# Attention output schedule on the tensor engine: probability-times-value products, their signals and their place in the step loop

A Trainium2 kernel in raw Bass, reviewed for correctness before it was run.

## The reference

~~~python
import jax, jax.numpy as jnp
from jax import lax
import numpy as np
D_MODEL = 1024
BATCH = 1
SEQ = 1024
DEPTH = 1
CHUNK = 64
N_LEFT_CHUNKS = 8
BAND_CHUNKS = N_LEFT_CHUNKS + 1
BAND = BAND_CHUNKS * CHUNK
LEFT_PAD = N_LEFT_CHUNKS * CHUNK
MIX_WIDTH = D_MODEL
CONV_WIDTH = MIX_WIDTH // 2
ATTN_WIDTH = MIX_WIDTH - CONV_WIDTH
HEAD_DIM = 64
N_HEADS = ATTN_WIDTH // HEAD_DIM
CONV_GROUPS = 8
CONV_K = 3
REL_CLIP = 128
D_FF = -(-8 * D_MODEL // (3 * 256)) * 256
PROJ_WIDTH = 3 * CONV_WIDTH + 3 * ATTN_WIDTH
EPS = 1e-6
NEG_INF = -1e30
kernel_name = "hybrid_shortconv_chunkattn_sandwich_trunk"
def rms_norm(x, g):
    xf = x.astype(jnp.float32)
    y = xf * lax.rsqrt(jnp.mean(xf * xf, axis=-1, keepdims=True) + EPS)
    return (y * g.astype(jnp.float32)).astype(x.dtype)
def group_rms_norm(y, g, n_groups):
    b, s, w = y.shape
    yf = y.astype(jnp.float32).reshape(b, s, n_groups, w // n_groups)
    yf = yf * lax.rsqrt(jnp.mean(yf * yf, axis=-1, keepdims=True) + EPS)
    return (yf.reshape(b, s, w) * g.astype(jnp.float32)).astype(y.dtype)
def short_gated_conv(h, b_gate, c_gate, w_conv):
    s = h.shape[1]
    u = c_gate * h
    up = jnp.pad(u, ((0, 0), (CONV_K - 1, 0), (0, 0)))
    out = up[:, 0:s] * w_conv[:, 0]
    for k in range(1, CONV_K):
        out = out + up[:, k:k + s] * w_conv[:, k]
    return b_gate * out
def chunked_band_attention(q, k, v, rel_bias):
    b, s, _ = q.shape
    nc = s // CHUNK
    qc = q.reshape(b, nc, CHUNK, N_HEADS, HEAD_DIM) * (HEAD_DIM ** -0.5)
    kp = jnp.pad(k, ((0, 0), (LEFT_PAD, 0), (0, 0))).reshape(b, nc + N_LEFT_CHUNKS, CHUNK, N_HEADS, HEAD_DIM)
    vp = jnp.pad(v, ((0, 0), (LEFT_PAD, 0), (0, 0))).reshape(b, nc + N_LEFT_CHUNKS, CHUNK, N_HEADS, HEAD_DIM)
    kb = jnp.concatenate([kp[:, o:o + nc] for o in range(BAND_CHUNKS)], axis=2)
    vb = jnp.concatenate([vp[:, o:o + nc] for o in range(BAND_CHUNKS)], axis=2)
    scores = jnp.einsum('bcqhd,bckhd->bhcqk', qc, kb).astype(jnp.float32)
    qi = jnp.arange(CHUNK)[:, None]
    kj = jnp.arange(BAND)[None, :]
    rel_idx = jnp.clip(qi - kj + LEFT_PAD, -REL_CLIP, REL_CLIP) + REL_CLIP
    bias = rel_bias.astype(jnp.float32)[:, rel_idx]
    key_pos = jnp.arange(nc)[:, None] * CHUNK - LEFT_PAD + jnp.arange(BAND)[None, :]
    valid = key_pos >= 0
    scores = jnp.where(valid[None, None, :, None, :], scores + bias[None, :, None], NEG_INF)
    p = jax.nn.softmax(scores, axis=-1).astype(v.dtype)
    o = jnp.einsum('bhcqk,bckhd->bcqhd', p, vb)
    return o.reshape(b, s, ATTN_WIDTH)
def setup_inputs(seed: int = 0) -> dict:
    key = jax.random.key(seed)
    ks = jax.random.split(key, 14)
    f32 = jnp.float32
    def gain(k, n):
        return 1.0 + 0.1 * jax.random.normal(k, (DEPTH, n), f32)
    return {
        "x": jax.random.normal(ks[0], (BATCH, SEQ, D_MODEL), f32),
        "w_in": jax.random.normal(ks[1], (DEPTH, D_MODEL, PROJ_WIDTH), f32) * D_MODEL ** -0.5,
        "w_conv": jax.random.normal(ks[2], (DEPTH, CONV_WIDTH, CONV_K), f32) * CONV_K ** -0.5,
        "rel_bias": 0.5 * jax.random.normal(ks[3], (DEPTH, N_HEADS, 2 * REL_CLIP + 1), f32),
        "g_conv_out": gain(ks[4], CONV_WIDTH),
        "g_attn_out": gain(ks[5], ATTN_WIDTH),
        "w_out": jax.random.normal(ks[6], (DEPTH, MIX_WIDTH, D_MODEL), f32) * MIX_WIDTH ** -0.5,
        "g_pre_mix": gain(ks[7], D_MODEL),
        "g_post_mix": gain(ks[8], D_MODEL),
        "g_pre_ffn": gain(ks[9], D_MODEL),
        "g_post_ffn": gain(ks[10], D_MODEL),
        "w_ffn_in": jax.random.normal(ks[11], (DEPTH, D_MODEL, 2 * D_FF), f32) * D_MODEL ** -0.5,
        "w_ffn_out": jax.random.normal(ks[12], (DEPTH, D_FF, D_MODEL), f32) * D_FF ** -0.5,
    }
def reference(x, w_in, w_conv, rel_bias, g_conv_out, g_attn_out, w_out,
              g_pre_mix, g_post_mix, g_pre_ffn, g_post_ffn, w_ffn_in, w_ffn_out):
    for l in range(DEPTH):
        h = rms_norm(x, g_pre_mix[l])
        proj = jnp.einsum('bsd,dp->bsp', h, w_in[l])
        hc, bg, cg, q, k, v = jnp.split(proj, 6, axis=-1)
        y_conv = short_gated_conv(hc, bg, cg, w_conv[l])
        y_attn = chunked_band_attention(q, k, v, rel_bias[l])
        y = jnp.concatenate([group_rms_norm(y_conv, g_conv_out[l], CONV_GROUPS),
                             group_rms_norm(y_attn, g_attn_out[l], N_HEADS)], axis=-1)
        y = jnp.einsum('bsm,md->bsd', y, w_out[l])
        x = x + rms_norm(y, g_post_mix[l])
        h = rms_norm(x, g_pre_ffn[l])
        gate, up = jnp.split(jnp.einsum('bsd,df->bsf', h, w_ffn_in[l]), 2, axis=-1)
        f = jnp.einsum('bsf,fd->bsd', jax.nn.silu(gate) * up, w_ffn_out[l])
        x = x + rms_norm(f, g_post_ffn[l])
    return x
_drawn_inputs = setup_inputs
def setup_inputs(seed=0):
    import zlib
    import numpy as np
    out = dict(_drawn_inputs(seed))
    spreads = {}
    factors = {}
    for name, (base, spread) in spreads.items():
        noise = np.random.default_rng([zlib.crc32(name.encode()), seed]).standard_normal(out[name].shape)
        drawn = base * np.exp(spread * noise) if base else spread * noise
        out[name] = __import__('jax').numpy.asarray(drawn.astype(out[name].dtype))
    for name, factor in factors.items():
        out[name] = (out[name] * factor).astype(out[name].dtype)
    return out
~~~

## The kernel before

This version passed the check below.

Parts that the change does not touch are left out, as marked.

~~~python
from contextlib import ExitStack, contextmanager
import concourse.bass as bass
from concourse import mybir
F32 = mybir.dt.float32
F32R = mybir.dt.float32r
I32 = mybir.dt.int32
ALU = mybir.AluOpType
ACT = mybir.ActivationFunctionType
P = 128
EPS = 1e-6
NEG = -1e30
class Chain:
    def __init__(self, engine, sem):
        self.engine, self.sem, self.count, self.base = engine, sem, 0, 0
    def __call__(self, instruction):
        instruction.then_inc(self.sem, 1)
        self.count += 1
        self.engine.wait_ge(self.sem, self.base + self.count)
    @contextmanager
    def loop(self, i, rounds, per_round):
        before = self.count
        self.base = i * per_round
# ... lines 23 to 26 left out
def trunk_layer(nc, x, w_in, w_conv, rel_bias, g_conv_out, g_attn_out, w_out, g_pre_mix, g_post_mix,
                g_pre_ffn, g_post_ffn, w_ffn_in, w_ffn_out, out):
    _, SEQ, D = x.shape
    _, CONV, TAPS = w_conv.shape
    _, HEADS, REL = rel_bias.shape
    ATTN = g_attn_out.shape[1]
    FF = w_ffn_out.shape[1]
    HD = ATTN // HEADS
    CLIP = (REL - 1) // 2
    CHUNK = 64
    LEFT = 8 * CHUNK
    NT = SEQ // P
    KT = D // P
    PAIRS = HEADS // 2
    UNITS = 2 * NT
    BAND = LEFT + P
    STEPS = NT + 1
    HALF = SEQ // 2
    NF = FF // P
    assert CONV // P == PAIRS and NT == 8 and KT == 8 and HD == 64 and D == SEQ == 1024 and NF == 22
    OUT0 = 2 * PAIRS
    PASSES = [(0, 1, 2), (3, 4, 5), (6, 7)]
    ROWS = [0, 1, 2, 4, 5, 6, 7, 3] + [3, 7, 6, 5, 0, 1, 2, 4] + [4, 2, 1, 0, 3, 7, 6, 5]
    LOAD = list(range(8)) + [7, 6, 5, 4] + list(range(8, 12)) + [11, 10, 9, 8] + list(range(12, 16))
    AGAIN = 8
    FIN0 = OUT0 + max(LOAD) + 1
    NOUT = len(PASSES) * KT
    OPS = 7
    PLAIN = 2
    ROUNDS = NF - PLAIN
    OP0 = FIN0 + 2 * PLAIN
    W0 = OP0 + OPS * ROUNDS
    FRONT = 6
    RAW0 = FRONT + FIN0 // 2 + PLAIN
    FRONT_ORDER = [(0, 6, 3, 1, 2, 4, 5)] + [tuple(range(OPS))] * (FRONT - 1)
    SPLIT_ORDER = FRONT_ORDER[:FRONT - 1] + [(0, 1, 2, 3, 4, 6, 5)]
    LAST_PLACES = (7, 0, 1, 2, 3, None, 5)
    NP = NF // 2
    CHUNKS = OPS * NP
    RING = 6
    SLOTS = 12
    LEAD = 9
    BY_TILE = 8
# ... lines 70 to 74 left out
    x2_d = nc.dram_tensor("x2_scratch", [SEQ, D], F32, kind="Internal").ap()
    a_d = nc.dram_tensor("act_scratch", [CHUNKS * P, 512], F32, kind="Internal").ap()
    t_d = nc.dram_tensor("weight_scratch", [4 * NP * P, 512], F32, kind="Internal").ap()
    v_d = nc.dram_tensor("value_scratch", [NT * P, 512], F32, kind="Internal").ap()
    y_d = nc.dram_tensor("conv_scratch", [(PAIRS - 1) * P, SEQ], F32, kind="Internal").ap()
    ERW = BAND + P - 1
    ext_row_d = nc.dram_tensor("bias_row_scratch", [HEADS, ERW], F32, kind="Internal").ap()
    ext_d = nc.dram_tensor("bias_scratch", [HEADS, P, ERW], F32, kind="Internal").ap()
    ctx = ExitStack()
    with ctx:
        def sb(name, shape, dt=F32):
            return ctx.enter_context(nc.sbuf_tensor(name, shape, dt))
        def sem(name):
            return ctx.enter_context(nc.semaphore(name))
        hT = sb("hT", [P, 2, KT, SEQ], F32R)
        with nc.sbuf_tensor("ws_plain", [P, 4, 2, D], F32) as ws_plain:
# ... lines 91 to 93 left out
        with nc.sbuf_tensor("arena", [P, NF * SEQ], F32) as arena:
# ... lines 95 to 116 left out
        gate = sb("gate", [P, 1])
        sq_junk = sb("sq_junk", [P, HD])
        psum = ctx.enter_context(nc.psum_tensor("psum", [P, 4 * 1024], F32))
        PP = [psum[:, n * 1024:(n + 1) * 1024] for n in range(4)]
# ... lines 121 to 123 left out
        BIAS = 8
        QN, KN = 13, 14
        V_ROWS = (3, 15, 7, 18)
        CV, CU, CR = 19, 20, 21
        X0 = 12
        STAGED = ((12, 0), (12, 512), (13, 0), (16, 0), (16, 512), (17, 0), (17, 512), (18, 0))
        CONV_ROWS = (18, 17, 16, CV)
# ... lines 131 to 143 left out
        def v_weights(part, k):
            return ws[:, k // 2, part, k % 2 * 512:(k % 2 + 1) * 512]
        def v_tile(i, at=0, width=512):
            return row(V_ROWS[i // 2], width, i % 2 * 512 + at)
        def v_bank(i):
            return PP[3][:, (i + 1) % 2 * HALF:((i + 1) % 2 + 1) * HALF]
        YS, XS, ODD = (16, 19, 12), (13, 14, 17, 18), 21
        EVEN = [row(20), row(15), row(20), o_raw[:, :, :].rearrange("p i c -> p (i c)")]
        XE = [row(20), misc[:, 0:SEQ]] * 2
        XO = [row(21), misc[:, SEQ:2 * SEQ]] * 2
        GPM, GPF = [misc[:, n * SEQ:(n + 1) * SEQ] for n in range(2)]
# ... lines 155 to 189 left out
        BANK = [psum[:, n * 512:(n + 1) * 512] for n in range(4)]
# ... lines 191 to 250 left out
        def first_a(c):
            both = ws[:, 3, c, :]
            return both[:, 0:3 * P], both[:, 512:512 + 3 * P]
        def a_at(c, tile):
            if c < 2:
                return [part[:, tile * P:(tile + 1) * P] for part in first_a(c)]
            return [hT[:, part, ROWS[c], tile * P:(tile + 1) * P] for part in range(2)]
        x_landed = [sem(f"x_landed{n}") for n in range(NT)]
        g_landed = sem("g_landed")
# ... lines 260 to 302 left out
        pT_dve = sem("pT_dve")
        o_psum = sem("o_psum")
        o_copied = sem("o_copied")
        o_back = sem("o_back")
        o_sq = sem("o_sq")
        o_ready = sem("o_ready")
        tile_free = sem("tile_free")
        conv_sq = sem("conv_sq")
        conv_factors = sem("conv_factors")
# ... lines 312 to 377 left out
        block = ctx.enter_context(nc.Block())
        def keys(u):
            i = u // 2
            first = max(0, i - LEFT // P)
            return first, (i - first + 1) * P
        OUT_AT = 256
        def scores_at(u):
            if keys(u)[1] == BAND:
                return 128
            return u // 2 % 2 * 512
# ... lines 388 to 391 left out
        def unit(t, u):
            return t * UNITS + u
        def tile(t, i):
            return t * NT + i
        LAST = PAIRS - 1
        AHEAD = 3
        FILLS = [[1] + [2] * 7 + [1]] * LAST + [[1] + [2] * 4 + [1] * 4]
        def pieces_ahead(t, s):
            return AHEAD + sum(map(sum, FILLS[:t])) + sum(FILLS[t][:s])
        def half_bank():
            return PP[3][:, HALF:SEQ]
        def pT_of(t, i):
            if i % 2 == 0:
                return turned[:, 2:4, :]
# ... lines 406 to 417 left out
        OT_BANKS = psum[:, 2560:3584]
        @block.sync
        def _(sp):
# ... lines 421 to 429 left out
            X_AFTER = {9: 4, 10: 5, 11: 6, 14: 7}
            o_hc, o_bg, o_cg, o_q, o_k, o_v = [CONV * n for n in range(6)]
            def load_front(n, slot):
                at = [(o_hc + t * P, o_cg + t * P) for t in range(3)] + [(o_bg, o_bg + P), (o_bg + 2 * P, o_hc + 3 * P),
                                                                       (o_q, o_k)]
                sp.dma_start(raw[:, slot, :].rearrange("p (k n) -> p k n", k=KT), win_d[:, :, at[n][slot]:at[n][slot] + P]
                             ).then_inc(raw_landed[slot], 16)
            def store_v(first, n, done):
                sp.wait_ge(v_copied, first + n)
                r, at = STAGED[first]
                sp.dma_start(v_d[first * P:(first + n) * P, :].rearrange("(e p) c -> p e c", p=P),
                             row(r, 512 * n, at).rearrange("p (e c) -> p e c", c=512)).then_inc(done, 16)
            def store_conv(t):
# ... lines 443 to 484 left out
            for g in range(OUT0, FIN0):
# ... lines 486 to 488 left out
                if g == OUT0 + 4:
                    sp.wait_ge(o_psum, PAIRS * NT)
                    sp.dma_start(GPM, g_post_mix[0].partition_broadcast(P)).then_inc(g_landed, 16)
                if g == OUT0 + 6:
# ... lines 493 to 542 left out
        def _(pool):
# ... lines 544 to 549 left out
            pool.wait_ge(consts_made, 3)
            nc.gpsimd.memset(group[0:HD, 0:1], 1.0).then_inc(consts_made, 1)
            pool.wait_ge(consts_made, 4)
            nc.gpsimd.memset(group[HD:P, 1:2], 1.0).then_inc(consts_made, 1)
            pool.wait_ge(consts_made, 5)
            chain = Chain(pool, pool_seq)
# ... lines 556 to 599 left out
            b3 = bias.rearrange("p (h b) -> p h b", h=HEADS)
            for n, (first, end) in enumerate(heads):
                pool.dma_start(b3[:, first:end, :], bass.AP(ext_d.tensor, first * P * ERW + P - 1,
                                                            [[ERW - 1, P], [P * ERW, end - first], [1, BAND]])
                               ).then_inc(bias_landed[n], 16)
            for n, (first, end) in enumerate(heads):
                pool.wait_ge(bias_landed[n], 16)
                nc.gpsimd.memset(b3[0:CHUNK, first:end, BAND - CHUNK:BAND], NEG).then_inc(bias_ready, 1)
                nc.gpsimd.memset(b3[CHUNK:P, first:end, 0:CHUNK], NEG).then_inc(bias_ready, 1)
            for t in range(PAIRS):
                o_norm_factors(t)
# ... lines 611 to 613 left out
                factors_to(factors[:, i:i + 1], var_pool[:, :], 1, done, value)
            def y_factor(i):
                pool.wait_ge(row_sq, NT + i + 1)
                norm_factor(i, ssq[:, 8:16], yrs, row_rs, NT + i + 1)
            def x2_factor(i):
                pool.wait_ge(x2_sq, i + 1)
                norm_factor(i, ssq[:, 16:24], x2rs, x2_rs, i + 1)
            y, x2 = y_factor, x2_factor
            for step, i in ((y, 0), (y, 1), (x2, 0), (y, 2), (x2, 1), (x2, 2), (y, 3), (y, 4), (x2, 3),
                            (y, 5), (x2, 4), (x2, 5), (y, 6), (y, 7), (x2, 6), (x2, 7)):
                step(i)
            def load_w(i):
                for n in range(2):
                    pool.dma_start(row(WOUT + n), fout_d[(2 * i + n) * P:(2 * i + n + 1) * P, :]).then_inc(wo_landed, 16)
            pool.wait_ge(t_lo, 16)
            load_w(0)
            for i in range(NP):
                pool.wait_ge(ta_made, 4 * i + 4)
                for p, src in ((1, t2), (2, t3), (3, t4), (4, t1)):
                    pool.dma_start(t_block(p, i), src).then_inc(t_stored, 16)
                pool.wait_ge(act_done, 4 * i + 4)
                for p, src in ((0, act11), (5, act12), (3, act22)):
                    pool.dma_start(a_block(p, i), src).then_inc(acts_stored, 16)
                pool.wait_ge(sa_made, 4 * i + 2)
                pool.dma_start(a_block(2, i), as3).then_inc(s3_stored, 16)
                pool.dma_start(a_block(4, i), as1).then_inc(s_stored, 16)
                if i < NP - 1:
                    pool.wait_ge(t_stored, 64 * (i + 1))
                    load_w(i + 1)
                pool.wait_ge(sa_made, 4 * i + 4)
                for p, src in ((1, as2), (6, as4)):
                    pool.dma_start(a_block(p, i), src).then_inc(s_stored, 16)
            pool.wait_ge(acts_stored, 48 * NP)
            pool.wait_ge(s_stored, 48 * NP)
            pool.wait_ge(s3_stored, 16 * NP)
            pool.wait_ge(out_done, NP)
            pool.dma_start(row(GPOST), g_post_ffn[0].partition_broadcast(P)).then_inc(gffn_landed, 16)
            for n in range(4):
                pool.wait_ge(x2_stored[n], 16 * (NT // 4))
            for n in range(NT):
                tile = (1, 3, 5, 7, 0, 2, 4, 6)[n]
                pool.wait_ge(out_done, NP + 5 * n + 5)
                pool.dma_start(row(X2_ROWS + n), x2_d[tile * P:(tile + 1) * P, :]).then_inc(x2_landed[n], 16)
            def mean_factor(n):
                chain(nc.gpsimd.tensor_scalar(var_pool[:, :], var_pool[:, :], 1.0 / D, EPS, ALU.mult, ALU.add))
                factors_to(rst[:, n:n + 1], var_pool[:, :], 1, f_rs, n + 1)
            for n in range(4):
                pool.wait_ge(f_sq, n + 1)
                chain(nc.gpsimd.tensor_copy(var_pool[:, :], ssq[:, 24 + n:25 + n]))
                mean_factor(n)
            for n in range(4):
                pool.wait_ge(out_ready, n + 1)
                pool.dma_start(out_d[(2 * n + 1) * P:(2 * n + 2) * P, :], row(ODD_ROWS + n)).then_inc(out_stored[n], 16)
            def first_sum(n):
                pool.wait_ge(f_sq, 5 + n)
                v = ssq[:, 28 + n:29 + n]
                chain(nc.gpsimd.tensor_scalar(v, v, 1.0, EPS, ALU.mult, ALU.add))
            def even_factor(n, second, value):
                pool.wait_ge(f_sq, value)
                chain(nc.gpsimd.tensor_tensor(var_pool[:, :], second, ssq[:, 28 + n:29 + n], ALU.add))
                factors_to(rst[:, 4 + n:5 + n], var_pool[:, :], 1, f_rs, 5 + n)
            for n in range(4):
                first_sum(n)
            for n in range(3):
                even_factor(n, ssq[:, 16 + n:17 + n], 9 + n)
            for n in range(4):
                pool.wait_ge(out_stored[n], 16)
        @block.tensor
        def _(pe):
            mm = nc.tensor.matmul
            tr = nc.tensor.transpose
            def transpose_h(n, src):
                pe.wait_ge(h_ready, n + 1)
                for k in range(KT):
                    to = h_psum(n, k // 4)[:, k % 4 * P:(k % 4 + 1) * P]
                    last = tr(to, row(src)[:, k * P:(k + 1) * P], ident[:, :])
                last.then_inc(hT_psum, 1)
            def project(slot, k, pair, columns=((0, HALF), (HALF, SEQ)), signal=True, to=None,
                        passes=((0, 0), (0, 1), (1, 0))):
                parts = [ws[:, slot, part, :] for part in range(2)]
                w = [part[:, k * P:(k + 1) * P] for part in parts]
                for wp, hp in passes:
                    for at, end in columns:
                        last = mm(PP[pair][:, at:end] if to is None else to, w[wp], hT[:, hp, k, at:end],
                                  start=(k == 0 and (wp, hp) == (0, 0)), stop=(k == KT - 1 and wp == 1))
                if k == KT - 1 and signal:
                    last.then_inc(chunk_used, 1)
                return last
            def scores(t, s):
                (first, n), start = keys(2 * s), scores_at(2 * s)
                pieces = ((start, 512), (512, start + n)) if n == BAND else ((start, start + max(n, 256)),)
                for at, end in pieces:
                    for n_pass, (qp, kp) in enumerate(((0, 0), (0, 1), (1, 0))):
                        for h in range(2):
                            heads = slice(h * HD, (h + 1) * HD)
                            last = mm(PP[h][:, at:end], q_parts[qp][heads, s * P:(s + 1) * P],
                                      k_parts[kp][heads, first * P + at - start:first * P + end - start],
                                      start=n_pass == 0, stop=n_pass == 2)
                last.then_inc(scores_psum, 1)
            def transpose_p(t, i):
                n = keys(2 * i)[1] // P
                for u in (2 * i, 2 * i + 1):
                    for j in range(min(n, 4)):
                        last = tr(pT_block(u, j), s_sb[u % 4][:, j * P:(j + 1) * P], ident[:, :])
                if n <= 4:
                    last.then_inc(pT_psum, 1)
                if i in (2, 4, 6):
                    turn_back(t, i - 2)
                elif n > 4:
                    pe.wait_ge(tile_free, tile(t, i - 1) + 1)
                if n > 4:
                    for u in (2 * i, 2 * i + 1):
                        last = tr(pT_block(u, 4), s_sb[u % 4][:, 4 * P:5 * P], ident[:, :])
                    last.then_inc(pT_psum, 1)
            def times_v(t, i):
                for tile_i in (i, i + 1):
                    first, n = keys(2 * tile_i)
                    at = OUT_AT + tile_i % 2 * P
                    for j in range(n // P):
                        for h in range(2):
                            last = mm(PP[3][h * HD:(h + 1) * HD, at:at + P], v_tile(first + j, t * P + h * HD, HD),
                                      pT_of(t, tile_i)[:, h, j * P:(j + 1) * P], start=(j == 0), stop=(j == n // P - 1))
                last.then_inc(o_psum, 2)
            def turn_back(t, i):
                pe.wait_ge(o_copied, tile(t, i) + 2)
                for n in range(2):
                    last = tr(PP[3][:, OUT_AT + n * P:OUT_AT + (n + 1) * P], o_turned[:, n * P:(n + 1) * P], ident[:, :])
                last.then_inc(o_back, 2)
            def piece(q):
                g, half, kk = q // 8, q % 8 // 4, q % 4
                if kk == 0:
                    pe.wait_ge(w_split, g + 1)
                    if half:
                        pe.wait_ge(half_free[0], g + 1)
                    elif g == 0:
                        pe.wait_ge(v_copied, NT)
                    else:
                        pe.wait_ge(half_free[1], g)
                for k in (2 * kk, 2 * kk + 1):
                    last = project(g % 2, k, 3, ((half * HALF, (half + 1) * HALF),), half == 1, half_bank())
                if kk == 3 and half == 0:
                    last.then_inc(half_used, 1)
            def output(t, i):
                copied(t, i + 1)
                pe.wait_ge(tile_free, tile(t, i) + 1)
                times_v(t, i)
            def step(t, s):
                if s == 0:
                    pe.wait_ge(qk_ready, t * 2 + 2)
                if s == 3 and t == 0:
                    pe.wait_ge(v_back, 64)
                if s in (3, 5, 7):
                    output(t, s - 3)
                if scored(t, s):
                    if unit(t, s) > 0:
                        pe.wait_ge(biased, unit(t, 2 * s))
                    for i in scored(t, s):
                        scores(t, i)
                if s == 0 and t > 0:
                    turn_back(t - 1, NT - 2)
                if s == NT and t == LAST:
                    pe.wait_ge(biased, PAIRS * UNITS)
                    transpose_o(t, PP[1])
                if s > 0:
                    pe.wait_ge(exp_done, unit(t, 2 * s))
                    if s in (2, 4):
                        pe.wait_ge(pT_act, tile(t, s - 1))
                    if s == 1 and t == 0:
                        pe.wait_ge(conv_mixed, PAIRS - 1)
                    if s == 2 and t > 1:
                        pe.wait_ge(oT_read, t - 1)
                    transpose_p(t, s - 1)
                    if s == 1 and t > 1:
                        pe.wait_ge(tile_free, tile(t, 0) + 1)
                        transpose_o(t - 1, OT_BANKS)
                for q in range(pieces_ahead(t, s), pieces_ahead(t, s + 1)):
                    piece(q)
                if s == NT:
                    output(t, NT - 2)
            def copied(t, i):
                pe.wait_ge(pT_act, tile(t, i) + 1)
                if i >= 4:
                    pe.wait_ge(pT_dve, t * 4 + i - 3)
            def transpose_o(t, bank):
                pe.wait_ge(o_ready, t)
                for i in range(NT):
                    last = tr(bank[:, i * P:(i + 1) * P], row(CR, P, i * P), ident[:, :])
                last.then_inc(oT_psum, 1)
            def conv_stats(bank):
                pe.wait_ge(consts_made, 5)
                for i in range(NT):
                    last = mm(bank[:, 2 * i:2 * i + 2], row(CU, P, i * P), group[:, :], start=True, stop=True)
                return last
            def conv_norms(bank, first, n):
                for b in range(n):
                    last = tr(bank[:, b * P:(b + 1) * P], row(CR, P, (first + b) * P), ident[:, :])
                return last
            def values(i, steps, part):
                for j in steps:
                    if part != 1:
                        pe.wait_ge(v_hi, j + 1)
                    else:
                        pe.wait_ge(v_split, j + 1)
                    if i == 0 and part != 2 and j < 2:
                        pe.wait_ge(h0_hi, 1)
                    else:
                        pe.wait_ge(hT_done if part == 2 else hT_hi, i + 1)
                    wp, hp = ((0, 0), (1, 0), (0, 1))[part]
                    for k in (2 * j, 2 * j + 1):
                        last = mm(v_bank(i), hT[:, hp, k, i * P:(i + 1) * P], v_weights(wp, k),
                                  start=(k == 0 and part == 0), stop=k == 7 and part == (1 if i < 2 else 2))
                return last
            def keep_warm(n):
                for _ in range(n):
                    tr(PP[3][:, HALF:HALF + P], ident[:, :], ident[:, :])
            def spread_g():
                pe.wait_ge(g_landed, 16)
                tr(PP[1][:, 0:KT], g_rows, ident[0:KT, 0:KT]).then_inc(g_turned, 1)
                pe.wait_ge(g_copied, 1)
                for k in range(KT):
                    last = tr(PP[2][:, k * P:(k + 1) * P], g_columns[:, k:k + 1].broadcast_to([P, P]), ident[:, :])
                last.then_inc(g_turned, 1)
            def transpose_first(half):
                pe.wait_ge(h_ready if half else h0_ready, 1)
                for k in range(4 * half, 4 * half + 4):
                    last = tr(PP[0][:, k * P:(k + 1) * P], row(X0)[:, k * P:(k + 1) * P], ident[:, :])
                last.then_inc(hT_psum if half else h0_psum, 1)
            pe.wait_ge(consts_made, 2)
            keep_warm(6)
            spread_g()
            keep_warm(10)
            transpose_first(0), transpose_first(1)
            HIGH, LOW_W, LOW_H = 0, 1, 2
            values(0, (0,), HIGH), values(0, (0,), LOW_W)
            values(0, (1,), HIGH)
            transpose_h(1, X0 + 1)
            values(0, (2,), HIGH), values(0, (0, 1), LOW_H)
            values(1, (0, 1), HIGH)
            values(0, (1,), LOW_W)
            values(1, (2,), HIGH), values(1, (0, 1), LOW_W)
            values(0, (2,), LOW_H)
            values(0, (3,), HIGH), values(0, (3,), LOW_H), values(1, (3,), HIGH)
            values(1, (0, 1, 2, 3), LOW_H)
            values(0, (2,), LOW_W), values(1, (2,), LOW_W)
            transpose_h(2, X0 + 2)
            values(0, (3,), LOW_W).then_inc(v_psum, 1)
            values(1, (3,), LOW_W).then_inc(v_psum, 1)
            def bank_of_h(n):
                pe.wait_ge(hT_done, n + 1)
                if n % 2 == 0:
                    pe.wait_ge(e_copied, n // 2 + 1)
                else:
                    pe.wait_ge(t_first, n + 1)
            for i in range(2, NT - 1):
                bank_of_h(i - 2)
                transpose_h(i + 1, X0 + i + 1)
                pe.wait_ge(v_copied, i - 1)
                for part in (HIGH, LOW_W, LOW_H):
                    last = values(i, range(4), part)
                last.then_inc(v_psum, 1)
            pe.wait_ge(v_copied, NT - 2)
            for j in range(4):
                for part in (HIGH, LOW_W, LOW_H):
                    last = values(NT - 1, (j,), part)
                last.then_inc(v_used if j < 3 else v_psum, 1)
            def front_multiply(n, i):
                pe.wait_ge(front_lo, split(n, i))
                if n == 0 and i == 0:
                    bank_of_h(NT - 2)
                if n == 0 and i == 6:
                    bank_of_h(NT - 1)
                if n == 0 and i == 1:
                    pe.wait_ge(t_lo, NT)
                if n > 0 and i in (0, 1, 2, 4):
                    pe.wait_ge({0: c11_done, 1: u2_made, 2: c21_made, 4: c12_made}[i], n)
                if i == 3:
                    pe.wait_ge(p1_copied, n + 1)
                if i == 5:
                    pe.wait_ge(u3_made, n + 1)
                if n > 0 and i == 6:
                    pe.wait_ge(c22_made, n + 1)
                hi, lo = front_w(n, i)
                fresh_bank = i != 3 and (n == 0 or i != 6)
                for k in range(4):
                    for w, part in ((hi, 0), (hi, 1), (lo, 0)):
                        last = mm(blocks(front_bank(n, i)), w[:, k * P:(k + 1) * P], b_operand(i, part, k),
                                  start=fresh_bank and k == 0 and w is hi and part == 0,
                                  stop=k == 3 and w is lo, skip_group_check=True)
                last.then_inc(prod, 1)
            def stats(t):
                pe.wait_ge(conv_sq, t + 1)
                if t == 0:
                    pe.wait_ge(v_copied, NT)
                else:
# ... lines 908 to 927 left out
            def out_pair(i):
                return i % 4 if i < 6 else i - 4
            def down(c, first, last_k, between=None):
                tiles, slot = PASSES[c // KT], out_slot(c)
                for n, tile in enumerate(tiles):
                    pair = PP[out_pair(tile)]
                    hi, lo = a_at(c, tile)
                    if first:
                        first(n)
                    for a, wp in ((hi, 0), (hi, 1), (lo, 0)):
                        for half in range(2):
                            last = mm(pair[:, half * 512:(half + 1) * 512], a, ws[:, slot, wp, half * 512:(half + 1) * 512],
                                      start=(first is not None and a is hi and wp == 0), stop=(last_k and a is lo))
                    if last_k and n < len(tiles) - 1:
                        last.then_inc(y_psum, 1)
# ... lines 943 to 965 left out
            BEFORE = {12: 1, 21: 4, 23: 5}
            INSIDE = {2: transpose_last_o, 10: rows_inside(0), 13: rows_inside(2), 19: rows_inside(3)}
            for c in range(len(PASSES) * KT):
# ... lines 969 to 980 left out
                def begin(n, p=p):
# ... lines 982 to 984 left out
                    if p == 0 and n == 2:
                        pe.wait_ge(tile_free, PAIRS * NT + 1)
                    if p == 1 and n == 0:
                        pe.wait_ge(mix_done, 1)
# ... lines 989 to 1028 left out
            def multiply(n, i, free=()):
# ... lines 1030 to 1035 left out
                for k in range(4):
                    for w, part in ((hi, 0), (hi, 1), (lo, 0)):
                        last = mm(blocks(bank), w[:, k * P:(k + 1) * P], b_operand(i, part, k),
                                  start=fresh_bank and k == 0 and w is hi and part == 0,
                                  stop=k == 3 and w is lo, skip_group_check=True)
# ... lines 1041 to 1053 left out
            def out_tile(c, n, at=0, end=512, spare=False):
# ... lines 1055 to 1057 left out
                for a, b in ((ah, bh), (ah, bl), (al, bh)):
                    fresh_bank = c == CHUNKS - BY_TILE if spare else i == 0 and p < OPS - 1
                    last = mm(bank[:, at:end], a[:, n * P:(n + 1) * P], b[:, at:end],
                              start=fresh_bank and a is ah and b is bh,
                              stop=i == NP - 1 and a is al, skip_group_check=True)
# ... lines 1063 to 1088 left out
        def _(act):
# ... lines 1090 to 1153 left out
            SUM_OF = {1: 3, 2: 2, 4: 1, 6: 4}
# ... lines 1155 to 1181 left out
            def spread_conv(t):
                act.wait_ge(conv_factors, t + 1)
                if 0 < t < LAST:
                    act.wait_ge(conv_norm, t)
                go(row(CR).rearrange("p (g d) -> p g d", d=HD),
                   crs[:, :].rearrange("p (g o) -> p g o", o=1).broadcast_to([P, 16, HD]), ACT.Copy
                   ).then_inc(conv_rs, 1)
            scale = HD ** -0.5
            def first_high(dst, src, e, done, factor):
                act.wait_ge(*done)
# ... lines 1192 to 1223 left out
            def exp(t, u):
                act.wait_ge(biased, unit(t, u) + 1)
                _, n = keys(u)
                go(s_sb[u % 4][:, 0:n], s_sb[u % 4][:, 0:n], ACT.Exp, bias=nmax[:, u % 4:u % 4 + 1],
                   accum_out=lsum[:, u:u + 1]).then_inc(exp_done, 1)
            def read_pT(t, i):
                n = min(keys(2 * i)[1], 512)
                act.wait_ge(pT_psum, tile(t, i) + 1)
                src = psum[:, 2048:2048 + 2 * P].rearrange("p (h x) -> p h x", h=2) if i == 0 else \
                    PP[2].rearrange("p (h x) -> p h x", h=2)[:, :, 0:n]
                go(pT_of(t, i)[:, :, 0:n], src, ACT.Copy).then_inc(pT_act, 1)
            def square_o(t, u):
                act.wait_ge(tile_free, tile(t, u // 2) + 2)
                if unit(t, u):
                    act.wait_ge(o_sq, unit(t, u))
                go(sq_junk[:, :], o_raw[:, u // 2, (u % 2) * HD:(u % 2 + 1) * HD], ACT.Square,
                   scale=HD ** -0.5, accum_out=osq[:, u:u + 1]).then_inc(o_sq, 1)
            def read_half(g, dst, half):
                at = half * HALF
# ... lines 1243 to 1393 left out
            MADE = {1: 3, 2: 2, 4: 1, 6: 4}
# ... lines 1395 to 1484 left out
        def _(dve):
# ... lines 1486 to 1611 left out
            def conv_stats_read(t):
                dve.wait_ge(conv_stat, t + 1)
                if t > 0:
                    dve.wait_ge(conv_factors, t)
                ts(var[:, :], PP[3][:, 0:16], 1.0 / HD, EPS, ALU.mult, ALU.add).then_inc(conv_var, 1)
            def conv_mix(t):
                dve.wait_ge(conv_norm, t + 1)
# ... lines 1619 to 1699 left out
            conv_mix(2)
            nc.vector.memset(gate[:, :], 0.0).then_inc(tile_free, 1)
            chain(nc.vector.memset(nmax[:, :], 0.0))
            scale = HD ** -0.5
            def first_low(dst, hi, src, e, value, factor):
                dve.wait_ge(qk_high, value)
# ... lines 1706 to 1718 left out
            def add_bias(t, u):
                (_, n), at = keys(u), scores_at(u)
                dve.wait_ge(scores_psum, t * NT + u // 2 + 1)
                if u == 6:
                    dve.wait_ge(pT_psum, tile(t, 2))
                if unit(t, u) >= 1:
                    dve.wait_ge(biased, unit(t, u))
# ... lines 1726 to 1732 left out
            def read_pT(t, i):
                dve.wait_ge(pT_psum, tile(t, i) + 1)
                nc.vector.tensor_copy(pT_of(t, i)[:, :, 512:BAND], psum[:, 3072:3328].rearrange("p (h x) -> p h x", h=2)
                                      ).then_inc(pT_dve, 1)
            def copy_o(t, i):
                dve.wait_ge(o_psum, tile(t, i) + 2)
                nc.vector.tensor_copy(o_turned, PP[3][:, OUT_AT:OUT_AT + 2 * P]).then_inc(o_copied, 2)
            def read_o(t, i):
                dve.wait_ge(o_back, tile(t, i) + 2)
                nc.vector.tensor_copy(o_raw[:, i:i + 2, :].rearrange("p i c -> p (i c)"), PP[3][:, OUT_AT:OUT_AT + 2 * P]
                                      ).then_inc(tile_free, 2)
            def read_half(t, j, half):
                g, at = 2 * t + j, half * HALF
# ... lines 1746 to 1760 left out
            CG, BG = 0, 1
# ... lines 1762 to 1826 left out
            def o_scale(t):
                dve.wait_ge(o_rs, t)
                tt(row(CR).rearrange("p (u d) -> p u d", d=HD),
                   o_raw[:, :, :].rearrange("p i (h d) -> p (i h) d", h=2),
                   rst[:, :].rearrange("p (u o) -> p u o", o=1).broadcast_to([P, UNITS, HD]),
                   ALU.mult).then_inc(o_ready, 1)
                dve.wait_ge(o_ready, t)
# ... lines 1834 to 1884 left out
            def conv_last_stats(_):
                dve.wait_ge(conv_stat, PAIRS)
                ts(var[:, :], PP[3][:, 0:16], 1.0 / HD, EPS, ALU.mult, ALU.add).then_inc(conv_var, 1)
            def conv_last(_):
                dve.wait_ge(conv_norm, PAIRS)
# ... lines 1890 to 1962 left out
            def sum_weights(i, k):
# ... lines 1964 to 1967 left out
                dve.wait_ge(ta_made, i * 4 + k + 1)
            def ffn_in(i, j, n, first=False):
                def more(k):
                    if j == 0:
                        sum_acts(i, k, None if first else i * 48)
                    else:
                        sum_weights(i + 1, k)
# ... lines 1975 to 2132 left out
_INS = ["x", "w_in", "w_conv", "rel_bias", "g_conv_out", "g_attn_out", "w_out", "g_pre_mix", "g_post_mix",
        "g_pre_ffn", "g_post_ffn", "w_ffn_in", "w_ffn_out"]
def kernel(**inputs):
# ... lines 2136 to 2140 left out
    for name in _INS:
        a = np.ascontiguousarray(inputs[name])
        arrays[f"in_{name}"] = a
        args.append(nc.dram_tensor(f"in_{name}", a.shape, mybir.dt.from_np(a.dtype), kind="ExternalInput").ap())
    out = nc.dram_tensor("out_0", inputs["x"].shape, F32, kind="ExternalOutput").ap()
# ... lines 2146 to 2148 left out
~~~

## The change

The product of the turned probabilities with V was issued for two query tiles together, at steps 3, 5, 7 and at the end of step 8. The change issues it for one tile per step, starting at step 2, so the tensor engine gets even work and each product follows closely on the copy of its probabilities. `o_psum` now rises by one per tile, so the consumers that wait for a pair still see the same totals. The wait for a free output area stays on the even tile of each pair, and the wait for V moves to step 2 with the first product.

~~~diff
--- before.py
+++ after.py
@@ -725,16 +725,15 @@
                     for u in (2 * i, 2 * i + 1):
                         last = tr(pT_block(u, 4), s_sb[u % 4][:, 4 * P:5 * P], ident[:, :])
                     last.then_inc(pT_psum, 1)
             def times_v(t, i):
-                for tile_i in (i, i + 1):
-                    first, n = keys(2 * tile_i)
-                    at = OUT_AT + tile_i % 2 * P
-                    for j in range(n // P):
-                        for h in range(2):
-                            last = mm(PP[3][h * HD:(h + 1) * HD, at:at + P], v_tile(first + j, t * P + h * HD, HD),
-                                      pT_of(t, tile_i)[:, h, j * P:(j + 1) * P], start=(j == 0), stop=(j == n // P - 1))
-                last.then_inc(o_psum, 2)
+                first, n = keys(2 * i)
+                at = OUT_AT + i % 2 * P
+                for j in range(n // P):
+                    for h in range(2):
+                        last = mm(PP[3][h * HD:(h + 1) * HD, at:at + P], v_tile(first + j, t * P + h * HD, HD),
+                                  pT_of(t, i)[:, h, j * P:(j + 1) * P], start=(j == 0), stop=(j == n // P - 1))
+                last.then_inc(o_psum, 1)
             def turn_back(t, i):
                 pe.wait_ge(o_copied, tile(t, i) + 2)
                 for n in range(2):
                     last = tr(PP[3][:, OUT_AT + n * P:OUT_AT + (n + 1) * P], o_turned[:, n * P:(n + 1) * P], ident[:, :])
@@ -753,18 +752,19 @@
                     last = project(g % 2, k, 3, ((half * HALF, (half + 1) * HALF),), half == 1, half_bank())
                 if kk == 3 and half == 0:
                     last.then_inc(half_used, 1)
             def output(t, i):
-                copied(t, i + 1)
-                pe.wait_ge(tile_free, tile(t, i) + 1)
+                copied(t, i)
+                if i % 2 == 0:
+                    pe.wait_ge(tile_free, tile(t, i) + 1)
                 times_v(t, i)
             def step(t, s):
                 if s == 0:
                     pe.wait_ge(qk_ready, t * 2 + 2)
-                if s == 3 and t == 0:
+                if s == 2 and t == 0:
                     pe.wait_ge(v_back, 64)
-                if s in (3, 5, 7):
-                    output(t, s - 3)
+                if s >= 2:
+                    output(t, s - 2)
                 if scored(t, s):
                     if unit(t, s) > 0:
                         pe.wait_ge(biased, unit(t, 2 * s))
                     for i in scored(t, s):
@@ -788,9 +788,9 @@
                         transpose_o(t - 1, OT_BANKS)
                 for q in range(pieces_ahead(t, s), pieces_ahead(t, s + 1)):
                     piece(q)
                 if s == NT:
-                    output(t, NT - 2)
+                    output(t, NT - 1)
             def copied(t, i):
                 pe.wait_ge(pT_act, tile(t, i) + 1)
                 if i >= 4:
                     pe.wait_ge(pT_dve, t * 4 + i - 3)
~~~

## The check

The check is the build for the chip, then a run in the instruction-level simulator with its race detector on. The run must end, and the outputs must be finite and agree with the reference within bounds. The ways it can end:

A. it passes
B. a data race: two accesses to the same memory (SBUF, PSUM or DRAM) that nothing orders, a PSUM bank conflict among them
C. a semaphore race: a wait that different increments can meet, or an increment or clear that is not ordered with a wait and can change what the wait sees
D. deadlock or hang: instructions wait on each other for ever, whether the build finds the cycle, the simulator stops, or the run times out
E. NaN or inf turns up in an output or on the way
F. wrong values: finite, but they differ from the reference by more than the check allows
G. a read of memory that was never written or still holds another tile's data, or an access out of bounds
H. the build refuses the kernel: no space, an operand or instruction that the hardware rules do not allow, or a check of the builder such as low-precision accumulation
I. the chip stops the program with an error

## The review, before the run

**Counts.** `times_v` now adds 1 per tile, which is 8 per head pair and 32 in all. `copy_o` waits `tile(t, i) + 2`, which still means both tiles of the pair. The SP wait `o_psum >= PAIRS * NT` is still met. Safe.

**Probability buffers.** `pT_of` alternates by parity. Tile i is consumed at step i+2, and `transpose_p(t, i+2)`, whose `pT_psum` permits the overwrite, is issued at step i+3 in PE order. Tile 7 is consumed at the end of step 8 after `copied(t, 7)`. Safe.

**PP[2] reuse.** `transpose_p(t, s-1)` must follow the ACT read of tile s-2. From step 2 on, `copied(t, s-2)` now gives that at every step. Safe.

**Output columns against `turn_back`.** `turn_back(t, 0)` runs in step 3, after tiles 0 and 1. `times_v(t, 2)` in step 4 waits `tile_free >= tile(t, 2) + 1`, so `read_o(t, 0)` is done. Pairs 2, 4 and 6 follow the same pattern. Odd tiles need no such wait, because their pair already holds the area.

**Fifth block in the same bank (psum 3072:3328).** DVE's `read_pT` is covered by `pT_dve` in `copied`. The interleaved transposes fall between finished accumulation groups, so cleared `has_written` bits cost nothing. Safe.

**Deadlock.** PE now waits for `read_o(t, 0)` before `scores(t, 4)`, and for `read_o(t, 2)` before `scores(t, 6)`. This hangs only if DVE places those reads after `add_bias` of the same step, and that order is in omitted lines. Old code let the fifth-block transpose follow `turn_back` with no wait, which suggests DVE does `read_pT(t, 4)` and then `read_o(t, 2)` in step 5. On that order there is no cycle. The `v_back` wait moves one step earlier, and nothing visible makes that load depend on PE step 2.

**Least trusted: the start of step 2 for t = 2 and 3.** At step 1 with `t > 1`, PE runs `transpose_o(t - 1, OT_BANKS)`, with `OT_BANKS = psum[:, 2560:3584]`. Block i lands at 2560 + 128i, so block 6 occupies 3328:3456 and blocks 4 to 7 fill bank 6.

The first product writes `PP[3][:, 256:384]`, which is 3072 + 256 = 3328 up to 3456. Those are exactly the columns of block 6.

The guard is `if s == 2 and t > 1: pe.wait_ge(oT_read, t - 1)`, which stands before `transpose_p` in step 2. Previously the first `times_v` came at step 3, after that wait. Now `if s >= 2: output(t, s - 2)` runs at the top of step 2, before it.

Could another wait cover this?
- `tile_free >= tile(t, 0) + 1` was already met before `transpose_o`, so it says nothing about the later read.
- `copied(t, 0)` asks only for ACT's copy of tile 0. Its `pT_psum` signal precedes `transpose_o` in PE order. If that copy implied the `oT` read, the `oT_read` wait would be redundant beside the existing `pT_act` wait at s = 2.
- The step 1 pieces wait on `w_split` and `half_free[0]` for a half finished in step 0, before the turned output exists.
- The `biased` and `exp_done` waits of step 2 come after `output`.

PE can therefore write block 6 with a `start=True` matmul while the reader is still taking the normalised output of an earlier head pair. The bytes overlap. Bank 6 is also shared in all quadrants, which the Trainium skill's PSUM page calls a collision between TensorE and another engine. t = 0 and t = 1 do not take this path. The race detector should report it before any comparison of values.

Shapes, dtypes and slices are unchanged per matmul, so the build should accept it.

A 8%, B 71%, C 1%, D 12%, E 1%, F 5%, G 1%, H 1%, I 0%

Forecast: B

## The result

The version failed with a data race.

~~~text
PsumBankConflict: PSUM bank conflict (core 0): DVE READ(psum) and the earlier PE WRITE(psum) both use PSUM bank 6, partitions 0-31, and nothing orders them: the earlier instruction is PE instruction #1484 and engine DVE is only synchronized with PE instructions through #1471. Two engines may not access one 2048-byte PSUM bank within the same 32-partition quadrant at the same time, reads included and whether or not their bytes overlap (here partitions 0-63 on PE and 0-127 on DVE): the bank is one single-ported RAM per partition and the hardware does not arbitrate. On trn2 the NEFF runs to completion and NRT reports TRAINIUM_NC_ERROR_TYPE_PSUM_COLLISION (NRT_EXEC_COMPLETED_WITH_ERR, code 1004), a colliding read can return corrupted data and a colliding Activation or DVE write is mostly dropped; measured for every pairing of a PE write, an Activation read or write and a DVE read or write in one block, clean across quadrants and across banks. Order the two with a semaphore wait, or put them on different banks. (neuron-cc's scheduler fences such pairs, in a pass concourse does not run; Tile serializes the accesses to each PSUM bank.)
Prior Instruction I-2864 :  PE Matmult wait:S[tile_free]>=17 out=[dt.float32@psum_set+3328:[[4096, 64], [1, 128]]] in=[dt.float32@misc_set+1280:[[2560, 128], [1, 128]], dt.float32@arena_set+3328:[[22528, 128], [1, 64]]] start_tensor_calc=True stop_tensor_calc=True tile_size=(128, 64) tile_position=(0, 0) 
Current Instruction I-7707 : DVE TensorScalarPtr wait:S[oT_psum]>=1 out=[dt.float32@arena_set+4096:[[22528, 128], [1, 1024]]] in=[dt.float32@psum_set+2560:[[4096, 128], [1, 1024]], dt.float32@params_set+4:[[20, 128], [1, 1]]] op0=AluOpType.mult reverse0=False op1=AluOpType.bypass reverse1=False apply_transpose=False is_tensor_scalar_addr=False is_scalar_tensor_tensor=False is_tensor_tensor_scan=False negate_second_output=False  update:S[oT_read]++1
~~~

## The repair

A later version passed the same check. Against the failing version:

~~~diff
--- before.py
+++ after.py
@@ -756,38 +756,38 @@
                 copied(t, i)
                 if i % 2 == 0:
                     pe.wait_ge(tile_free, tile(t, i) + 1)
                 times_v(t, i)
             def step(t, s):
                 if s == 0:
                     pe.wait_ge(qk_ready, t * 2 + 2)
                 if s == 2 and t == 0:
                     pe.wait_ge(v_back, 64)
+                if s == 2 and t > 1:
+                    pe.wait_ge(oT_read, t - 1)
                 if s >= 2:
                     output(t, s - 2)
                 if scored(t, s):
                     if unit(t, s) > 0:
                         pe.wait_ge(biased, unit(t, 2 * s))
                     for i in scored(t, s):
                         scores(t, i)
                 if s == 0 and t > 0:
                     turn_back(t - 1, NT - 2)
                 if s == NT and t == LAST:
                     pe.wait_ge(biased, PAIRS * UNITS)
                     transpose_o(t, PP[1])
                 if s > 0:
                     pe.wait_ge(exp_done, unit(t, 2 * s))
                     if s in (2, 4):
                         pe.wait_ge(pT_act, tile(t, s - 1))
                     if s == 1 and t == 0:
                         pe.wait_ge(conv_mixed, PAIRS - 1)
-                    if s == 2 and t > 1:
-                        pe.wait_ge(oT_read, t - 1)
                     transpose_p(t, s - 1)
                     if s == 1 and t > 1:
                         pe.wait_ge(tile_free, tile(t, 0) + 1)
                         transpose_o(t - 1, OT_BANKS)
                 for q in range(pieces_ahead(t, s), pieces_ahead(t, s + 1)):
                     piece(q)
                 if s == NT:
                     output(t, NT - 1)
             def copied(t, i):
~~~

## Which parts matter

Each of these was run through the same check:

- only the part of the repair at lines 765 to 765 (from `if s >= 2:`) of the failing version: passed the check
- only the part of the repair at lines 783 to 784 (from `if s == 2 and t > 1:`) of the failing version: failed with a data race, as before

## Why

**The fault.** The change puts the first product of a head pair at the top of step 2 with `if s >= 2:` / `output(t, s - 2)`. The wait for the reader of the turned output stays further down the same step: `if s == 2 and t > 1:` / `pe.wait_ge(oT_read, t - 1)`, just before `transpose_p`. PE runs in program order, so the product is issued before that wait.

**The place.** At step 1 with `t > 1`, PE runs `transpose_o(t - 1, OT_BANKS)` into `psum[:, 2560:3584]`. These are banks 5 and 6, at 512 fp32 per bank. Block 6 of the turned output lies at 2560 + 6·128 = 3328, up to 3456. The product of tile 0 writes `PP[3]` at `OUT_AT`, which is 3072 + 256 = 3328, up to 3456. The columns are the same and the bank is bank 6.

**The trip.** The PE instruction in the message waits `tile_free>=17`. `tile(t, 0) + 1` is 17 at t = 2. Its output is `psum_set+3328`, as computed. The DVE instruction reads `psum_set+2560` over 1024 columns, waits `oT_psum>=1` and raises `oT_read`. The first `transpose_o` comes in step 1 of t = 2, so value 1 fits. The wait that step 2 placed too late is `oT_read` >= 1, which that very DVE instruction supplies.

The instruction numbers fit as well. Step 1 of t = 2 runs two pieces (`FILLS[2][1]` is 2). Each piece has two k and three passes, so there are 12 matmuls. If waits are not numbered and #1471 is the last transpose of `transpose_o`, the pieces are #1472 to #1483. The first matmul of `times_v` is then #1484, the number in the message.

**Why no other wait helps.** PE already waited for `tile_free` at 17 before `transpose_o`. `copied(t, 0)` asks for ACT's copy of tile 0, whose `pT_psum` signal precedes `transpose_o` in PE order. Neither concerns the DVE read.

**Why the old version passed.** The old first `output` was at step 3, after the `oT_read` wait of step 2. That wait stands directly in front of `transpose_p`, and ACT reads tile 1's probabilities from `PP[2]`, columns 2048:3072, which share bank 5 with the turned output. By position alone it also covered bank 6 for the later product. Moving the first product from the top of step 3 to the top of step 2 removed that cover.

**The repair.** It adds the same wait above `if s >= 2:` and deletes the later copy. The runs of parts decide: the added wait alone passed, and the deletion alone failed with a data race as before. The added lines are the cure. The deletion is tidying, because a wait that PE has already met earlier in the step adds nothing.

This is a cure and does not merely silence the checker. `oT_read` is raised by the reading DVE instruction itself, so PE cannot start overwriting block 6 until the read has ended. The passing run also shows that the per-tile schedule with this wait did not deadlock in the simulator.

**Not settled.** The run stopped at t = 2. The same hole stands in the code at t = 3, but no run shows a conflict there. The message lists the PE write as the earlier access; whether the values would also have come out wrong was not run.

## On a chip

Yes, harm is to be expected whenever the timing lets the product start before the DVE read has ended. The Trainium skill's PSUM page says that a TensorE write and a VectorE read of one bank and quadrant at the same time raise a collision and that the reader mostly gets wrong data; the code shows besides that the product overwrites block 6, so a late read would take the new product even without a collision in the same cycle. No chip run was shown.

## The review in hindsight

The review named both the letter and the cause. The deciding step was to turn both regions into absolute columns, "Those are exactly the columns of block 6", and then to place the guard in PE order: "Now `if s >= 2: output(t, s - 2)` runs at the top of step 2, before it." It went on to ask whether another wait covered the gap, and its answers for `tile_free`, `copied` and the step 1 pieces agree with the message. The `tile_free>=17` there is one of the waits it had dismissed.

It predicted t = 2 and 3; the run confirms t = 2 only. Its 12% for deadlock rested on omitted lines, and the repaired version, which keeps the per-tile schedule, passed.

## What to carry to other kernels

When an instruction moves earlier on its engine, list every wait it used to stand behind and no longer does. A wait placed for one instruction can protect later ones by position alone, here bank 6 as well as bank 5. Turn each PSUM slice into absolute columns and banks before deciding that two users are separate, and look, ahead of the write, for a wait on the semaphore that the other engine's read itself raises. Counts that still add up, as `o_psum` did, say nothing about this order.
